# A change to a kernel

A Trainium2 kernel in Tile. Each change is traced through the code before it is run; then its result is given, and at the end why.

## The inputs

From the reference program:

~~~python
D_MODEL = 1024
BATCH = 1
SEQ = 256
DEPTH = 2
CTX_LEN = 256
GRID_W = 64
GLA_HEADS = 4
GLA_KEY = D_MODEL // 2
GLA_VAL = D_MODEL
GLA_DK = GLA_KEY // GLA_HEADS
GLA_DV = GLA_VAL // GLA_HEADS
GLA_GATE_RANK = 16
GLA_TAU = 16.0
GLA_CHUNK = 64
MLA_HEADS = D_MODEL // 128
MLA_Q_RANK = 3 * D_MODEL // 8
MLA_KV_RANK = D_MODEL // 4
MLA_NOPE = 128
MLA_ROPE = 64
MLA_V = 128
MLA_SCALE = (MLA_NOPE + MLA_ROPE) ** -0.5
ROPE_F = MLA_ROPE // 4
ROPE_BASE = 10000.0
Q_BLOCK = 128
CONV_CH = D_MODEL
CONV_WIDTH = 31
D_FF = 128 * ((8 * D_MODEL // 3 + 127) // 128)
FFN_CONV_WIDTH = 3
DN_ALPHA = (2.0 * DEPTH) ** 0.25
DN_BETA = (8.0 * DEPTH) ** -0.25
NORM_EPS = 1e-6
IN_SPLITS = (GLA_KEY, GLA_KEY, GLA_VAL, GLA_VAL, GLA_GATE_RANK, GLA_GATE_RANK,
             MLA_Q_RANK, MLA_KV_RANK, MLA_ROPE, 2 * CONV_CH, 3 * D_MODEL)
N_IN = sum(IN_SPLITS)
N_MIXERS = 4
HEAD_DIM = 64
N_HEADS = D_MODEL // HEAD_DIM
ROT_DIM = HEAD_DIM // 4
ROPE_THETA = 500000.0
N_HEADS_DIL = 8
def setup_inputs(seed=0):
    out = dict(first_inputs(seed))
    for name, value in second_inputs(seed + 1).items():
        if name != "x":
            out[name + "_2"] = value
    return out
def setup_inputs(seed=0):
    import zlib
    import numpy as np
    out = dict(_drawn_inputs(seed))
    spreads = {}
    factors = {'ctx': 7.696,
     'c_ctx': 4.781,
     'b_ada': 5.178,
     'b_in': 8.0,
     'gla_wa_f': 8.0,
     'gla_ba_f': 8.0,
     'gla_wa_b': 8.0,
     'gla_ba_b': 8.0,
     'gla_norm_g': 8.0,
     'mla_q_norm': 8.0,
     'mla_kv_norm': 8.0,
     'mla_wuq': 8.0,
     'mla_wukv': 3.214,
     'mla_wo': 2.933,
     'conv_db': 8.0,
     'conv_ln_g': 8.0,
     'conv_ln_b': 8.0,
     'ffn_db': 8.0,
     'g_ple_2': 7.563}
    for name, (base, spread) in spreads.items():
        noise = np.random.default_rng([zlib.crc32(name.encode()), seed]).standard_normal(out[name].shape)
        drawn = base * np.exp(spread * noise) if base else spread * noise
        out[name] = __import__('jax').numpy.asarray(drawn.astype(out[name].dtype))
    for name, factor in factors.items():
        out[name] = (out[name] * factor).astype(out[name].dtype)
    return out
~~~

## The kernel

This version passes the check below. Parts that the changes do not touch are left out, as marked.

~~~python
from contextlib import ExitStack
from fractions import Fraction
import numpy as np
import concourse.bass as bass
from concourse import mybir
F32 = mybir.dt.float32
F32R = mybir.dt.float32r
BF16 = mybir.dt.bfloat16
I32 = mybir.dt.int32
U8 = mybir.dt.uint8
ALU = mybir.AluOpType
AF = mybir.ActivationFunctionType
AX = mybir.AxisListType
PSUM = bass.MemoryType.PSUM
P = 128
D = 1024
NK = 8
TX = 256
T2 = 512
ALPHA = 4.0 ** 0.25
EPS = 1e-6
MLA_SCALE = 192.0 ** -0.5
FFC = 22
NEG = -1.0e30
CQ, CK, CV, CR = 0, 512, 1024, 2048
CAF, CAB, CMQ, CMKV, CMKR, CCONV, CGATE = 3072, 3088, 3104, 3488, 3744, 3808, 5856
def _fm(v):
    return np.asarray(v).reshape(-1, P).T
def _ws(w, width):
    k, m = w.shape
    return w.reshape(k // P, P, m // width, width).transpose(2, 1, 0, 3).reshape(m // width, P, -1)
def _as(w, kper, width):
    k, n = w.shape
    a = w.reshape(k // (P * kper), kper, P, n // width, width)
    return a.transpose(3, 0, 2, 1, 4).reshape(-1, P, kper * width)
def _pairs(a, b):
    k = a.shape[0]
    return np.stack([a.reshape(k, -1, P), b.reshape(k, -1, P)], axis=2).reshape(k, -1)
# ... lines 39 to 70 left out
_SMALL = {"b_in": (8928,), "conv_dw": (31, 1024), "conv_db": (1024,), "conv_ln_g": (1024,), "conv_ln_b": (1024,),
          "gla_norm_g": (1024,), "mla_q_norm": (384,), "mla_kv_norm": (256,), "ln1_g": (1024,), "ln1_b": (1024,),
          "ln2_g": (1024,), "ln2_b": (1024,), "ffn_dw": (3, 5632), "ffn_db": (5632,)}
_, OFF = _small({k: np.zeros(v, np.float32) for k, v in _SMALL.items()})
G2 = ["g_mix_pre", "g_mix_post", "g_ffn_pre", "g_ffn_post", "g_ple"]
def _consts():
# ... lines 77 to 104 left out
    c["k_lmask"] = m.reshape(P, -1)
    c["k_tri"] = np.concatenate([np.where(j >= i, -1.0, 0.0), -np.ones((P, P))], axis=1).astype(np.float32)
    c["k_sbm"] = np.concatenate([np.eye(P), np.where(j < i, 0.0, NEG)], axis=1).astype(np.float32)
    dm = np.full((P, 2, 3, TX), NEG)
# ... lines 109 to 125 left out
    def put(name, arr):
        o[name] = f(arr)
# ... lines 128 to 165 left out
    put("dv", np.concatenate([_as(wd[:, g, 2], 2, 512) for g in range(3)]))
    put("dlo", _ws(a["w_out_dil_2"][0], 256))
    for i in range(2):
        put(f"ffi{i}", _ws(a["w_ff_in_2"][i], P))
        put(f"ffo{i}", _ws(a["w_ff_out_2"][i], P))
        put(f"plg{i}", _ws(a["w_ple_gate_2"][i], P))
        put(f"ple{i}", _ws(a["w_ple_2"][i], 512))
    put("pT", np.stack([a["p_2"][i, 0].T.reshape(2, P, TX).transpose(1, 0, 2).reshape(P, 512) for i in range(2)]))
    put("g2", np.concatenate([_fm(a[n + "_2"][i]) for i in range(2) for n in G2], axis=1))
    put("pos", a["positions_2"].astype(np.int32).reshape(2, P).T)
    for k, v in _consts().items():
        put(k, v)
    return o
class Builder:
    HP = 100000
    CAT = ((1, 2), (2, 6))
    AAT = (0, 2, 4, 6)
    AM = 1
    AF = (8, 0)
    FILL = (((2, 2, 2), (2, 2, 2)), ((0, 0, 0), (0, 0, 0)))
    W2 = (4, 4)
    LP = 400
    CPM = 5
    GRP = 3
    GRO = 2
    CONVS = ((0, 1, 1, 1), (1, 1, 1, 1))
    PLB = 3
    ATB = 3
    def __init__(self, tc, I, out, dump=None, upto=None):
        self.tc, self.nc, self.I, self.out = tc, tc.nc, I, out
        self.dumps = dump or {}
        self.upto = upto
        self.n = 0
    def t(self, pool, shape, dt=F32, tag=None, bufs=None):
        self.n += 1
        kw = {}
        if bufs is not None:
            kw["bufs"] = bufs
        return pool.tile(shape, dt, name=f"{tag}_{self.n}", tag=tag, **kw)
    def chunks(self, pool, n, dt, tag, k=NK, bufs=None):
        return [self.t(pool, [P, n], dt, tag, bufs or k) for _ in range(k)]
    marks = None
    def mark(self, name):
        if self.marks is not None:
            self.marks.append((int(self.nc.get_next_instruction_name()[2:]), name))
    def dump(self, name, aps):
        if name in self.dumps:
            for c, ap in enumerate(aps):
                self.nc.gpsimd.dma_start(out=self.dumps[name][:, c, :], in_=ap)
    def tmp(self, n=512, tag="tmp", bufs=2):
        return self.t(self.tp, [P, self.tw], F32, tag, bufs)[:, :n]
    def mmps(self):
        return self.t(self.pmm, [P, 512], F32, "mm")
    def atps(self):
        return self.t(self.pat, [P, 512], F32, "at") if self.pat else self.mmps()
    def bigps(self):
        return self.t(self.pbig, [P, 1024], F32, "big")
    def col(self, n=4):
        return self.t(self.tp, [P, 8], F32, "col", 8)[:, :n]
    def split(self, hi, lo, src):
        self.nc.scalar.copy(out=hi, in_=src)
        self.nc.vector.tensor_tensor(out=lo, in0=src, in1=hi.bitcast(F32), op=ALU.subtract)
    def load(self, ap, width):
        nc = self.nc
        with self.tc.high_priority(self.HP):
            wf = self.t(self.wp, [P, 1024], F32, "wf", self.wb[0])
            nc.sync.dma_start(out=wf[:, :width], in_=ap)
            wh = self.t(self.wp, [P, 1024], F32R, "wh", self.wb[1])
            wl = self.t(self.wp, [P, 1024], F32R, "wl", self.wb[1])
            nc.scalar.copy(out=wh[:, :width], in_=wf[:, :width])
            nc.vector.tensor_tensor(out=wl[:, :width], in0=wf[:, :width], in1=wh[:, :width].bitcast(F32), op=ALU.subtract)
        return wh, wl
    def mm3(self, ps, a, b, first, last):
        mm = self.nc.tensor.matmul
        mm(ps, a[0], b[0], start=first, stop=False)
        mm(ps, a[0], b[1], start=False, stop=False)
        mm(ps, a[1], b[0], start=False, stop=last)
    def ws(self, ap, k, x, c0, c1, width=P, ps=None, k0=0, first=True, last=True):
        w = self.load(ap, k * width)
        m = min(width, P)
        outs = []
        for i in range(max(1, width // P)):
            p = ps if ps is not None else self.mmps()
            for kk in range(k):
                o = kk * width + i * P
                self.mm3(p[:m, : c1 - c0], (w[0][:, o:o + m], w[1][:, o:o + m]),
                         (x[0][k0 + kk][:, c0:c1], x[1][k0 + kk][:, c0:c1]), first and kk == 0, last and kk == k - 1)
            outs.append(p)
        return outs
    def wsg(self, aps, x, c0, c1, k=NK):
        ws = [self.load(ap, k * P) for ap in aps]
        ps = [self.mmps() for _ in aps]
        for kk in range(k):
            for p, w in zip(ps, ws):
                self.mm3(p[:, : c1 - c0], (w[0][:, kk * P:kk * P + P], w[1][:, kk * P:kk * P + P]),
                         (x[0][kk][:, c0:c1], x[1][kk][:, c0:c1]), kk == 0, kk == k - 1)
        return ps
    def wsl(self, aps, x, c0, c1, group):
        group = min(group, self.GRP)
        if group:
            yield from self.wsg(aps[:group], x, c0, c1)
        for ap in aps[group:]:
            yield self.ws(ap, NK, x, c0, c1)[0]
    def as_(self, name, base, nb, x, toks, n=512, kper=2):
        pss = [self.mmps() for _ in toks]
        for b in range(nb):
            w = self.load(self.I[name][base + b], kper * n)
            for ps, tk in zip(pss, toks):
                for kk in range(kper):
                    k = b * kper + kk
                    sl = slice(tk * P, tk * P + P)
                    self.mm3(ps[:, :n], (x[0][k][:, sl], x[1][k][:, sl]),
                             (w[0][:, kk * n:kk * n + n], w[1][:, kk * n:kk * n + n]), k == 0, k == nb * kper - 1)
        return pss
    @staticmethod
    def sub(ap, off, dims):
        return bass.AP(tensor=ap.tensor, offset=ap.offset + off, ap=[ap.ap[0]] + [list(d) for d in dims])
    def pin(self):
        return self.tc.keep_in_program_order(self.nc.scalar.preload_act_table_set("natural_log_exp_and_others"))
    def tokens(self, S, n, ones, ps, o):
        for j in range(n // P):
            self.nc.tensor.matmul(ps[:, o + j:o + j + 1], S[:, j * P:(j + 1) * P], ones, start=True, stop=True)
    def spread(self, cols, n):
        ps = self.atps()
        for j in range(n // P):
            self.nc.tensor.matmul(ps[:, j * P:(j + 1) * P], self.sub(cols, j, [[0, P]]), self.ident, start=True, stop=True)
        return ps
    def rsq(self, v, m):
        r = self.col(m)
        self.nc.gpsimd.tensor_tensor(out=r, in0=v, in1=self.mhalf[:, :m], op=ALU.pow)
        return r
    def rms_cols(self, S, n, ones):
        m = n // P
        ps = self.atps()
        self.tokens(S, n, ones, ps, 0)
        v = self.col(m)
        self.nc.vector.tensor_scalar(out=v, in0=ps[:, :m], scalar1=EPS, scalar2=None, op0=ALU.add)
        return self.rsq(v, m)
    def rms_bc(self, S, n, ones):
        return self.spread(self.rms_cols(S, n, ones), n)
    def sumsq(self, S, c, src, n, sq=None):
        nc = self.nc
        if c == 0:
            nc.scalar.activation(out=S, in_=src, func=AF.Square)
        else:
            sq = self.tmp(n, "sq") if sq is None else sq
            nc.scalar.activation(out=sq, in_=src, func=AF.Square)
            nc.vector.tensor_tensor(out=S, in0=S, in1=sq, op=ALU.add)
    def ln_start(self, pool, n):
        return [self.t(pool, [P, 512], F32, x, 1)[:, :n] for x in ("lnK", "lnS", "lnQ")]
    def ln_chunk(self, st, z, c, n, prev, sq=None):
        nc = self.nc
        K, S, Q = st
        if c == 0:
            ps = self.atps()
            nc.tensor.matmul(ps[:, :n], self.ones128, z, start=True, stop=True)
            nc.scalar.copy(out=K, in_=ps[:, :n])
        nc.vector.tensor_tensor(out=z, in0=z, in1=K, op=ALU.subtract)
        if c == 1:
            nc.vector.tensor_tensor(out=S, in0=prev, in1=z, op=ALU.add)
        elif c > 1:
            nc.vector.tensor_tensor(out=S, in0=S, in1=z, op=ALU.add)
        self.sumsq(Q, c, z, n, sq)
    def fill(self, n):
        for _ in range(n):
            self.ada_next()
    def ln_end(self, st, n, fill=(0, 0, 0)):
        nc = self.nc
        _, S, Q = st
        m = n // P
        self.fill(fill[0])
        ps = self.atps()
        self.tokens(S, n, self.one_1024, ps, 0)
        self.tokens(Q, n, self.one_1024, ps, m)
        mean = self.atps()
        nc.tensor.matmul(mean[:, :n], self.ones1024, S, start=True, stop=True)
        a, b, v = self.col(m), self.col(m), self.col(m)
        nc.vector.tensor_copy(out=a, in_=ps[:, :m])
        nc.vector.scalar_tensor_tensor(out=b, in0=a, scalar=-1.0, in1=a, op0=ALU.mult, op1=ALU.mult)
        nc.vector.scalar_tensor_tensor(out=v, in0=ps[:, m:2 * m], scalar=EPS, in1=b, op0=ALU.add, op1=ALU.add)
        r = self.rsq(v, m)
        self.fill(fill[1])
        r = self.spread(r, n)
        self.fill(fill[2])
        return mean, r
    def ln_apply(self, z, mean, r, n):
        nc = self.nc
        nc.vector.tensor_tensor(out=z, in0=z, in1=mean[:, :n], op=ALU.subtract)
        nc.vector.tensor_tensor(out=z, in0=z, in1=r[:, :n], op=ALU.mult)
    def ada_next(self):
        next(self.adas, None)
    def ada_start(self, half, pool):
        ps = self.mmps()
        for k in range(NK):
            wa = self.t(pool, [P, 1024], F32, "wa", 16)
            with self.tc.high_priority(self.HP):
                self.nc.sync.dma_start(out=wa, in_=self.I["ada0"][half, k])
            self.ada_mm(ps[:, :256], k, [wa[:, j * 256:j * 256 + 256] for j in range(4)])
        self.ada_end(ps, 2, 0, 0, half * 4)
    def ada_steps(self, l, which):
        ps = self.mmps()
        for k in range(NK):
            w = []
            for v in range(2):
                with self.tc.high_priority(self.HP):
                    wf = self.t(self.wp, [P, 1024], F32, "wf", self.wb[0])
                    self.nc.sync.dma_start(out=wf, in_=self.I["ada"][l, which + v, k])
                w += [wf[:, 0:512], wf[:, 512:1024]]
            self.ada_mm(ps, k, w)
            if k < NK - 1:
                yield
        self.ada_end(ps, 4, l, which, 0)
        yield
    def ada_mm(self, ps, k, w):
        for j in range(4):
            self.nc.tensor.matmul(ps[j * 32:j * 32 + 32], self.cf[:, k, :], w[j], start=k == 0, stop=k == NK - 1, skip_group_check=True)
    def ada_end(self, ps, nm, l, which, c0):
        nc = self.nc
        ms = self.tmp(nm * P, "sq")
        nc.scalar.copy(out=ms, in_=ps[:, :nm * P])
        pt = self.atps()
        for m in range(nm):
            nc.tensor.matmul(self.sub(pt, 2 * m, [[2 * nm, 4], [1, 2]]), ms[:, m * P:(m + 1) * P], self.sel, start=True, stop=True)
        for v in range(2):
            dst = self.mod[l][:, which + v, c0:c0 + 2 * nm, :]
            src = pt[:, v * 4 * nm:(v + 1) * 4 * nm].rearrange("p (c s) -> p c s", s=2)
            bias = self.sub(self.bada, l * 48 + (which + v) * 8 + c0, [[1, 2 * nm], [0, 2]])
            nc.vector.scalar_tensor_tensor(out=dst, in0=src, scalar=1.0 if which + v in (1, 4) else 0.0, in1=bias, op0=ALU.add, op1=ALU.add)
    def modcol(self, l, which, c, s):
        return self.mod[l][:, which, c, s:s + 1]
    def sm(self, l, name, c=0):
        o = OFF[name] + c
        return self.small[l][:, o:o + 1]
    def fold(self, l, which, lg, g, b):
        nc = self.nc
        f = self.t(self.cp, [P, 2, NK, 2], F32, "fold", 2)
        sc, sh = self.mod[l][:, which + 1], self.mod[l][:, which]
        gg = self.sub(self.small[lg], OFF[g], [[1, NK], [0, 2]])
        bb = self.sub(self.small[lg], OFF[b], [[1, NK], [0, 2]])
        nc.vector.tensor_tensor(out=f[:, 0], in0=sc, in1=gg, op=ALU.mult)
        nc.vector.tensor_tensor(out=f[:, 1], in0=sc, in1=bb, op=ALU.mult)
        nc.vector.tensor_tensor(out=f[:, 1], in0=f[:, 1], in1=sh, op=ALU.add)
        return f
    def affine(self, hi, lo, src, scale, bias, streams):
        nc = self.nc
        n = TX * streams
        v = self.tmp(n)
        for s in range(streams):
            sl = slice(s * TX, s * TX + TX)
            nc.scalar.activation(out=v[:, sl], in_=src[:, sl], func=AF.Identity, scale=scale(s), bias=bias(s))
        self.split(hi[:, :n], lo[:, :n], v)
    def conv_proj(self, l, h, cv, st, c, streams):
        nc = self.nc
        n = TX * streams
        pa = self.ws(self.I[f"wconv{l}"][2 * c], NK, h, 0, n)[0]
        yield
        self.mark(f"conv{l}")
        pg = self.ws(self.I[f"wconv{l}"][2 * c + 1], NK, h, 0, n)[0]
        sg = self.tmp(n, "ffu", 3)
        nc.scalar.activation(out=sg, in_=pg[:, :n], func=AF.Sigmoid, bias=self.sm(l, "b_conv", 8 + c), scale=1.0)
        u = self.t(self.cvp, [P, 512], F32, "cvu", 1)[:, :n]
        nc.vector.scalar_tensor_tensor(out=u, in0=pa[:, :n], scalar=self.sm(l, "b_conv", c), in1=sg, op0=ALU.add, op1=ALU.mult)
        yield u
    def conv_taps(self, l, u, cv, st, c, streams):
        nc = self.nc
        n = TX * streams
        y = cv[c]
        nc.vector.tensor_scalar(out=y, in0=u, scalar1=self.sm(l, "dw", c * 31 + 15), scalar2=self.sm(l, "db", c), op0=ALU.mult, op1=ALU.add)
        y2 = y.rearrange("p (s t) -> p s t", t=TX)
        u2 = u.rearrange("p (s t) -> p s t", t=TX)
        for k in range(31):
            d = k - 15
            if d == 0:
                continue
            lo, hi = max(0, -d), TX - max(0, d)
            nc.vector.scalar_tensor_tensor(out=y2[:, :, lo:hi], in0=u2[:, :, lo + d:hi + d], scalar=self.sm(l, "dw", c * 31 + k),
                                           in1=y2[:, :, lo:hi], op0=ALU.mult, op1=ALU.add)
        self.ln_chunk(st, y, c, n, cv[0], u)
    def conv_post(self, l, cv, st, streams):
        nc = self.nc
        n = TX * streams
        mean, r = self.ln_end(st, n)
        for c in range(NK):
            self.ln_apply(cv[c], mean, r, n)
        for c in range(NK):
            nc.scalar.activation(out=cv[c], in_=cv[c], func=AF.Silu, scale=self.sm(l, "cg", c), bias=self.sm(l, "cb", c))
    def gla_v(self, l, h, hd):
        nc = self.nc
        bv = self.tmp(256, "ffu", 3)
        nc.sync.dma_start(out=bv, in_=self.I[f"bv{l}"][:, hd * 256:hd * 256 + 256])
        v = self.t(self.gp, [P, 4, 256], F32, "v", 2)
        pss = [self.mmps() for _ in range(2)]
        for b in range(2):
            w = self.load(self.I[f"wv{l}"][hd * 2 + b], 1024)
            for tk in range(4):
                ps = pss[tk // 2][:, tk % 2 * 256:tk % 2 * 256 + 256]
                for kk in range(4):
                    k = b * 4 + kk
                    sl = slice(tk * P, tk * P + P)
                    wk = slice(kk * 256, kk * 256 + 256)
                    terms = ((h[0], w[0]), (h[0], w[1]), (h[1], w[0]))
                    for i, (x, y) in enumerate(terms):
                        nc.tensor.matmul(ps, x[k][:, sl], y[:, wk], start=tk % 2 == 0 and k == 0 and i == 0, stop=k == 7 and i == 2, skip_group_check=True)
        for j in range(2):
            nc.vector.tensor_tensor(out=v[:, 2 * j:2 * j + 2, :], in0=pss[j].rearrange("p (a b) -> p a b", a=2), in1=self.sub(bv, 0, [[0, 2], [1, 256]]), op=ALU.add)
        return v
    def gla_r(self, l, h, r, c, n):
        ps = self.ws(self.I[f"wr{l}"][c], NK, h, 0, n)[0]
        self.nc.scalar.activation(out=r[c], in_=ps[:, :n], func=AF.Silu, bias=self.sm(l, "b_r", c), scale=1.0)
    def gla_af(self, l, h, zt):
        nc = self.nc
        ps = self.ws(self.I[f"waf{l}"][0], NK, h, 0, T2, width=32)[0]
        nc.gpsimd.memset(zt[32:33, :], 1.0)
        nc.scalar.activation(out=zt[0:32, :], in_=ps[:32, :], func=AF.Identity, bias=self.small[l][0:32, OFF["b_af"]:OFF["b_af"] + 1], scale=1.0)
    def gla_qk(self, l, hd, pq, pk, need_ctx):
        nc = self.nc
        qk = self.t(self.gp, [P, 2, T2], F32, "qk", 2)
        nq = T2 if need_ctx else TX
        nc.vector.tensor_scalar(out=qk[:, 0, :nq], in0=pq[:, :nq], scalar1=self.sm(l, "b_q", hd), scalar2=128.0 ** -0.5, op0=ALU.add, op1=ALU.mult)
        nc.scalar.activation(out=qk[:, 1, :], in_=pk, func=AF.Identity, bias=self.sm(l, "b_k", hd), scale=1.0)
        return qk
    def gla_unit(self, l, hd, s, qk, zt, wga, full, pin):
        nc = self.nc
        sl = slice(s * TX, s * TX + TX)
        tot = self.t(self.gp, [P, 3, TX], F32, "tota", 2)
        zp = self.atps()
        for d in range(2):
            nc.tensor.matmul(zp[:, d * TX:(d + 1) * TX], wga[:, d, :], zt[:, sl], start=True, stop=True)
        zc = self.tmp(512)
        nc.vector.tensor_scalar(out=zc, in0=zp, scalar1=-40.0, scalar2=None, op0=ALU.max)
        with self.tc.issue_after(pin.ins):
# ... lines 497 to 502 left out
        if full:
            q2 = self.sub(qk, s * TX, [[0, 2], [1, TX]])
            nc.vector.tensor_tensor(out=pl[:, 0:2, :], in0=q2, in1=tot[:, 0:2, :], op=ALU.mult)
        nc.scalar.copy(out=pl[:, 2:4, :], in_=self.sub(qk, T2 + s * TX, [[0, 2], [1, TX]]))
        att = None
        if full:
            att = self.t(self.gp, [P, 2, 2, P], F32, "att", self.ATB)
            dg = self.sub(att, 0, [[3 * P, 2], [1, P]])
            ps = self.atps()
            for jc in range(2):
                c = slice(s * TX + jc * P, s * TX + jc * P + P)
                nc.tensor.matmul(ps[:, jc * P:(jc + 1) * P], qk[:, 1, c], qk[:, 0, c], start=True, stop=True)
            nc.vector.tensor_tensor(out=dg, in0=ps[:, 0:TX].rearrange("p (c i) -> p c i", c=2), in1=self.sub(self.eye2, 0, [[0, 2], [1, P]]), op=ALU.mult)
        for lv in range(8):
# ... lines 517 to 520 left out
            if full:
                ps = self.atps()
                if lv < 7:
                    ki = self.t(self.gp, [P, TX], F32, "ki", 2)
                    nc.scalar.copy(out=self.sub(ki, 0, [[2 * w, nb], [w, 2], [1, w]]), in_=kv)
                for jc in range(2):
                    if lv < 7:
# ... lines 528 to 550 left out
    def gla_units(self, l, hd, qk, zt, need_ctx):
        wga = self.t(self.gp, [33, 2, P], F32, "wga", 2)
        self.nc.sync.dma_start(out=wga, in_=self.I[f"wga{l}"][hd])
        pin = self.pin()
        c = self.gla_unit(l, hd, 1, qk, zt, wga, need_ctx, pin)
        x = self.gla_unit(l, hd, 0, qk, zt, wga, True, pin)
        return c, x
    def gla_finish(self, l, hd, units, v, r, need_ctx):
# ... lines 559 to 566 left out
        nc.scalar.copy(out=kt, in_=tp.rearrange("p (a b) -> p a b", a=4))
# ... lines 568 to 571 left out
        st = self.t(self.gp, [P, 2, 256], F32, "st", 1)
        nc.scalar.copy(out=st, in_=sp.rearrange("p (d e) -> p d e", d=2))
        n = T2 if need_ctx else TX
        po = []
        S = self.tmp(n, "S", 1)
# ... lines 577 to 593 left out
    def rope(self, x, perm, cos, sin):
        nc = self.nc
        ps = self.atps()
        nc.tensor.matmul(ps[:, :TX], perm, x, start=True, stop=True)
        u = self.tmp(TX)
        nc.vector.tensor_tensor(out=u, in0=ps[:, :TX], in1=sin, op=ALU.mult)
        nc.vector.tensor_tensor(out=x, in0=x, in1=cos, op=ALU.mult)
        nc.vector.tensor_tensor(out=x, in0=x, in1=u, op=ALU.add)
    def mla_latents(self, l, h, lat, lo, hi, pool=None):
# ... lines 603 to 605 left out
        ones, g = (self.one_384, "mqg") if q else (self.one_256, "mkg")
        us = []
        S = self.t(pool, [P, n], F32, "lS") if pool else self.tmp(n, "S", 1)
# ... lines 609 to 619 left out
    def mla_kr(self, l, h, kr):
        ps = self.ws(self.I[f"wmla{l}"][5], NK, h, 0, T2)[0]
        self.nc.scalar.activation(out=kr, in_=ps, func=AF.Identity, bias=self.sm(l, "b_mla", 5), scale=1.0)
        self.rope(kr[:, 0:TX], self.perm, self.axial[:, 0:TX], self.axial[:, TX:T2])
# ... lines 624 to 649 left out
        ps = self.ws(self.I[f"wuqr{l}"][p], 3, ql, 0, nq)[0]
        nc.scalar.copy(out=qr[:, :nq], in_=ps[:, :nq])
# ... lines 652 to 659 left out
    def mla_probs(self, pr_, kr, u):
        nc = self.nc
        e, s, qc = u
        (qns, qr), (kns, _) = pr_
        es = slice(e * 64, e * 64 + 64)
        k0, nk = (0, T2) if s == 0 else (TX, TX)
        q = slice(s * TX + qc * P, s * TX + qc * P + P)
        sc = self.atps()[:, :nk]
        nc.tensor.matmul(sc, qns[e][:, q], kns[e][:, k0:k0 + nk], start=True, stop=False)
        nc.tensor.matmul(sc, qr[es, q], kr[es, k0:k0 + nk], start=False, stop=True)
        return self.softmax(sc, nk, MLA_SCALE)
    def mla_values(self, pr_, p, u, pr, st, y, nq):
# ... lines 672 to 675 left out
        kc = nk // P
        if s == 0 and qc == 0:
            st["o"] = self.mmps()
        if qc == 0:
            st["pt"] = self.t(self.ap, [P, 4, TX], F32, "pt", 2)
        o, pt = st["o"], st["pt"]
        tp = self.atps()
        for c in range(kc):
            nc.tensor.transpose(tp[:, c * P:(c + 1) * P], pr[:, c * P:(c + 1) * P], self.ident)
        nc.vector.tensor_copy(out=pt[:, :kc, qc * P:(qc + 1) * P], in_=tp[:, :nk].rearrange("p (c i) -> p c i", i=P))
        if qc == 1:
            for c in range(kc):
                nc.tensor.matmul(o[:, s * TX:(s + 1) * TX], v[:, k0 // P + c, e * P:(e + 1) * P], pt[:, c, :], start=c == 0, stop=c == kc - 1)
            if s == nq // TX - 1:
                nc.scalar.copy(out=y[2 * p + e], in_=o[:, :nq])
    def mla(self, l, lat, kr, y, conv):
        nq = T2 if l == 0 else TX
        units = [(e, s, qc) for e in range(2) for s in range(nq // TX) for qc in range(2)]
        wait, st = [], {}
        def flush(n):
            while len(wait) > n:
                self.mla_values(*wait.pop(0), st, y, nq)
        for p in range(4):
# ... lines 699 to 702 left out
            for i, u in enumerate(units):
                pr = self.mla_probs(pr_, kr, u)
                flush(1)
                wait.append((pr_, p, u, pr))
                if l == 0 and i in self.AAT:
                    self.ada_next()
                if i in self.CAT[len(units) // 8]:
                    conv(self.CONVS[1][p])
                    self.mark(f"mla{l}")
        self.mark(f"mla{l}")
        flush(0)
    def softmax(self, sc, n, scale):
        nc = self.nc
        st = self.col(4)
        nc.vector.tensor_reduce(out=st[:, 0:1], in_=sc, axis=AX.X, op=ALU.max)
        nc.vector.tensor_scalar(out=st[:, 1:2], in0=st[:, 0:1], scalar1=-scale, scalar2=None, op0=ALU.mult)
        pr = self.tmp(n, "ffu", 3)
        nc.scalar.activation(out=pr, in_=sc, func=AF.Exp, bias=st[:, 1:2], scale=scale, accum_out=st[:, 2:3])
        nc.vector.reciprocal(out=st[:, 3:4], in_=st[:, 2:3])
        nc.vector.tensor_scalar(out=pr, in0=pr, scalar1=st[:, 3:4], scalar2=None, op0=ALU.mult)
        return pr
    def merge(self, l, b, name, h, y, mg, n, first, hook):
        nc = self.nc
        for m in range(NK):
            pg = self.ws(self.I[f"wgate{l}"][b * 8 + m], NK, h, 0, n)[0]
            sg = self.tmp(n)
            nc.scalar.activation(out=sg, in_=pg[:, :n], func=AF.Sigmoid, bias=self.sm(l, "b_gate", b * 8 + m), scale=1.0)
            hook(m)
            if l == 0 and m < self.AM:
                self.ada_next()
            pw = self.ws(self.I[f"{name}{l}"][m], NK, y, 0, n)[0]
            if first:
                nc.vector.tensor_tensor(out=mg[m], in0=pw[:, :n], in1=sg, op=ALU.mult)
            else:
                nc.vector.tensor_tensor(out=sg, in0=pw[:, :n], in1=sg, op=ALU.mult)
                nc.vector.tensor_tensor(out=mg[m], in0=mg[m], in1=sg, op=ALU.add)
    def splitall(self, pool, src, n):
        hi = self.chunks(pool, n, F32R, "yh", bufs=11)
        lo = self.chunks(pool, n, F32R, "yl", bufs=11)
        for c in range(NK):
            self.split(hi[c], lo[c], src[c])
        return hi, lo
    def gated(self, l, ps, c, which, streams):
        u = self.tmp(TX * streams)
        for s in range(streams):
            sl = slice(s * TX, s * TX + TX)
            self.nc.scalar.activation(out=u[:, sl], in_=ps[:, sl], func=AF.Identity, scale=self.modcol(l, which, c, s))
        return u
    def layer(self, l, x_src, h):
        nc, tc = self.nc, self.tc
        ns = 2 if l == 0 else 1
        n = TX * ns
        ctx = l == 0
        lp = ExitStack()
        yp = lp.enter_context(tc.tile_pool(name=f"y{l}", bufs=1))
        sm = self.t(yp, [P, self.I["small"].shape[2]], F32, "small")
        nc.sync.dma_start(out=sm, in_=self.I["small"][l])
        self.small[l] = sm
        cv = self.chunks(yp, n, F32, "M")
        r = self.chunks(yp, n, F32, "R")
        cs = ExitStack()
        self.cvp = cs.enter_context(tc.tile_pool(name=f"cv{l}", bufs=1, side="right"))
        cst = self.ln_start(self.tp, n)
        left = list(range(NK))
        def conv_steps():
            for c in left:
                self.mark(f"conv{l}")
                for u in self.conv_proj(l, h, cv, cst, c, ns):
                    if u is None:
                        yield
                with tc.high_priority(-self.LP):
                    self.conv_taps(l, u, cv, cst, c, ns)
                yield
        steps = conv_steps()
        def conv(n=2):
            for _ in range(n):
                next(steps, None)
        lq = ExitStack()
        lk = ExitStack()
        kp = lk.enter_context(tc.tile_pool(name=f"kv{l}", bufs=1, side="right"))
        lat = [[None] * 3 + self.chunks(kp, T2, F32R, f"lat{x}", 2) for x in "hl"]
        kr = self.t(kp, [P, T2], F32, "kr")
        with tc.tile_pool(name=f"gla{l}", bufs=1) as self.gp:
# ... lines 786 to 789 left out
            def qk(hd):
                self.mark(f"glap{l}")
                pq = self.ws(self.I[f"wqk{l}"][2 * hd], NK, h, 0, nq)[0]
                pk = self.ws(self.I[f"wqk{l}"][2 * hd + 1], NK, h, 0, T2)[0]
                return self.gla_qk(l, hd, pq, pk, ctx)
            def units(hd, q):
                self.mark(f"gla{l}")
                return self.gla_units(l, hd, q, zt, ctx)
            def vv(hd):
                self.mark(f"glap{l}")
                return self.gla_v(l, h, hd)
            def fin(hd, u, v):
                self.mark(f"glaf{l}")
                self.gla_finish(l, hd, u, v, r, ctx)
            def rr(*cs_):
                self.mark(f"glap{l}")
                for c in cs_:
                    self.gla_r(l, h, r, c, n)
# ... lines 808 to 823 left out
        ys = lq.enter_context(tc.tile_pool(name=f"ym{l}", bufs=1))
        ym = self.chunks(ys, n, F32, "ym")
        with tc.tile_pool(name=f"lat{l}", bufs=1) as ap:
# ... lines 827 to 830 left out
            with tc.tile_pool(name=f"ls{l}", bufs=1) as sp:
                self.mla_latents(l, h, lat, 0, 3, sp)
            with tc.tile_pool(name=f"mla{l}", bufs=1) as self.ap:
# ... lines 834 to 836 left out
        ysp = lq.enter_context(tc.tile_pool(name=f"ys{l}", bufs=1))
# ... lines 838 to 841 left out
        def convs(m):
            if m % 3 == 1:
                conv()
                self.mark(f"mergeg{l}")
        def post(m):
            if m == self.CPM:
                self.mark(f"convpost{l}")
                self.conv_post(l, cv, cst, ns)
                self.mark(f"mergem{l}")
        self.merge(l, 0, "wo_gla", h, y, mg, n, True, convs)
        self.mark(f"splitm{l}")
        y = self.splitall(ysp, ym, n)
        self.mark(f"mergem{l}")
        self.merge(l, 1, "wo_mla", h, y, mg, n, False, post)
        self.dump(f"yconv{l}", cv)
        cs.close()
        self.mark(f"splitc{l}")
        y = self.splitall(ysp, cv, n)
        self.mark(f"mergec{l}")
        self.merge(l, 2, "wo_conv", h, y, mg, n, False, lambda m: None)
        self.mark(f"wout{l}")
        y = self.splitall(ysp, mg, n)
        z = self.chunks(yp, n, F32, "R")
        st = self.ln_start(self.tp, n)
        for c, ps in enumerate(self.wsl([self.I[f"wout{l}"][c] for c in range(NK)], y, 0, n, 4)):
            u = self.gated(l, ps, c, 2, ns)
            nc.vector.scalar_tensor_tensor(out=z[c], in0=x_src(c), scalar=ALPHA, in1=u, op0=ALU.mult, op1=ALU.add)
            self.ln_chunk(st, z[c], c, n, z[0])
        lq.close()
        if l == 1:
            self.xs.close()
        self.mark(f"ln1_{l}")
        mean, rs = self.ln_end(st, n, self.FILL[l][0])
        f = self.fold(l, 3, l, "l1g", "l1b")
        h2 = self.new_h()
        for c in range(NK):
            self.ln_apply(z[c], mean, rs, n)
            self.affine(h2[0][c], h2[1][c], z[c], lambda s: f[:, 0, c, s:s + 1], lambda s: f[:, 1, c, s:s + 1], ns)
        for c in range(NK):
            nc.scalar.activation(out=z[c], in_=z[c], func=AF.Identity, scale=self.sm(l, "l1g", c), bias=self.sm(l, "l1b", c))
        self.dump(f"x1_{l}", z)
        zz = self.chunks(yp, n, F32, "M")
        st = self.ln_start(self.tp, n)
        step = 8 if l == 0 else 11
        with tc.tile_pool(name=f"ff{l}", bufs=1) as fp:
            parts = [(a, min(a + step, FFC)) for a in range(0, FFC, step)]
            hid = {}
            def up(i):
                a, b = parts[i]
                k = b - a
                hd = (self.chunks(fp, n, F32R, "fh", k, 2 * step), self.chunks(fp, n, F32R, "fl", k, 2 * step))
                hid[i] = hd
                gen = self.wsl([self.I[f"wup{l}"][j] for j in range(2 * a, 2 * b)], h2, 0, n, 4 if i == 0 else 0)
                for j in range(a, b):
                    uv = []
                    for q in range(2):
                        ps = next(gen)
                        if l == 0 and j % 8 < self.AF[0] and q:
                            self.ada_next()
                        c = q * 22 + j
                        u = self.tmp(n, "ffu", 3)
                        nc.scalar.activation(out=u, in_=ps[:, :n], func=AF.Identity, scale=self.sm(l, "fdw", c * 3 + 1), bias=self.sm(l, "fdb", c))
                        u2 = u.rearrange("p (s t) -> p s t", t=TX)
                        p2 = ps[:, :n].rearrange("p (s t) -> p s t", t=TX)
                        for k, o, i0 in ((0, slice(1, TX), slice(0, TX - 1)), (2, slice(0, TX - 1), slice(1, TX))):
                            nc.vector.scalar_tensor_tensor(out=u2[:, :, o], in0=p2[:, :, i0], scalar=self.sm(l, "fdw", c * 3 + k),
                                                           in1=u2[:, :, o], op0=ALU.mult, op1=ALU.add)
                        uv.append(u)
                    nc.scalar.activation(out=uv[0], in_=uv[0], func=AF.Silu)
                    nc.vector.tensor_tensor(out=uv[1], in0=uv[0], in1=uv[1], op=ALU.mult)
                    self.split(hd[0][j - a], hd[1][j - a], uv[1])
            def down(i):
                a, b = parts[i]
                for c in range(NK):
                    ps = self.mmps()
                    for k0 in range(a, b, 8):
                        k1 = min(k0 + 8, b)
                        self.ws(self.I[f"wdn{l}"][c][:, k0 * P:k1 * P], k1 - k0, hid[i], 0, n, ps=ps, k0=k0 - a, first=k0 == a, last=k1 == b)
                    if l == 0 and c < self.AF[1]:
                        self.ada_next()
                    u = self.gated(l, ps, c, 5, ns)
                    if i == 0:
                        nc.vector.scalar_tensor_tensor(out=zz[c], in0=z[c], scalar=ALPHA, in1=u, op0=ALU.mult, op1=ALU.add)
                    else:
                        nc.vector.tensor_tensor(out=zz[c], in0=zz[c], in1=u, op=ALU.add)
                    if i == len(parts) - 1:
                        self.ln_chunk(st, zz[c], c, n, zz[0])
            self.mark(f"ffn{l}")
            up(0)
            for i in range(len(parts)):
                if i + 1 < len(parts):
                    up(i + 1)
                down(i)
        self.mark(f"ln2_{l}")
        mean, rs = self.ln_end(st, n, self.FILL[l][1])
        xs = self.xs if l == 0 else self.es
        xp = xs.enter_context(tc.tile_pool(name=f"x{l}", bufs=1, side="right"))
        out_x = self.chunks(xp, TX, F32, "x")
        h3 = None
        if l == 0:
            f = self.fold(1, 0, 0, "l2g", "l2b")
            h3 = self.new_h()
            for c in range(NK):
                self.ln_apply(zz[c], mean, rs, n)
                self.affine(h3[0][c], h3[1][c], zz[c], lambda s: f[:, 0, c, s:s + 1], lambda s: f[:, 1, c, s:s + 1], 2)
            for c in range(NK):
                nc.scalar.activation(out=out_x[c], in_=zz[c][:, :TX], func=AF.Identity, scale=self.sm(l, "l2g", c), bias=self.sm(l, "l2b", c))
        else:
            self.hp, self.hw = self.es.enter_context(tc.tile_pool(name="u", bufs=1, side="right")), TX
            u, S = h3 = self.new_h(), self.stat()
            for c in range(NK):
                self.ln_apply(zz[c], mean, rs, n)
                nc.scalar.activation(out=out_x[c], in_=zz[c], func=AF.Identity, scale=self.sm(l, "l2g", c), bias=self.sm(l, "l2b", c))
                self.enter(out_x, 0, S, u, c)
        self.dump(f"x2_{l}", out_x)
        lp.close()
        return h3, out_x
    def gcol(self, g, c):
        return self.g2[:, g * 8 + c:g * 8 + c + 1]
    def enter(self, hx, g, S, u, c):
        nc = self.nc
        nc.scalar.activation(out=u[0][c], in_=hx[c], func=AF.Copy, scale=self.gcol(g, c))
        nc.vector.scalar_tensor_tensor(out=u[1][c], in0=hx[c], scalar=self.gcol(g, c), in1=u[0][c].bitcast(F32), op0=ALU.mult, op1=ALU.subtract)
        self.sumsq(S, c, hx[c], TX)
    def factor(self, S):
        cols = self.rms_cols(S, TX, self.one_1024)
        ps = self.spread(cols, TX)
        r = self.t(self.tp, [P, TX], F32, "fac", 1)
        self.nc.scalar.copy(out=r, in_=ps[:, :TX])
        return cols, r
    def post(self, hx, g, yt, rs, c):
        nc = self.nc
        u = yt[c]
        nc.vector.scalar_tensor_tensor(out=u, in0=u, scalar=self.gcol(g, c), in1=rs[:, :TX], op0=ALU.mult, op1=ALU.mult)
        nc.vector.tensor_tensor(out=hx[c], in0=hx[c], in1=u, op=ALU.add)
    def take(self, yt, c, ps, S, scale=None):
        nc = self.nc
        if scale is None:
            nc.scalar.copy(out=yt[c], in_=ps[:, :TX])
        else:
            nc.vector.tensor_tensor(out=yt[c], in0=ps[:, :TX], in1=scale, op=ALU.mult)
        self.sumsq(S, c, yt[c], TX)
    def new_h(self):
        k = NK if self.hw == T2 else 2 * NK
        return self.chunks(self.hp, self.hw, F32R, "hh", bufs=k), self.chunks(self.hp, self.hw, F32R, "hl", bufs=k)
    def stat(self):
        return self.t(self.hp, [P, TX], F32, "S2", 2)
    def sb_mixer(self, u, o, S):
# ... lines 990 to 993 left out
        def qk(c):
            nonlocal fac
            q = self.t(self.mp, [P, TX], F32, "sq_", 3)
            k = self.t(self.mp, [P, TX], F32, "sk_", 3)
            pq = next(gen)
            if fac is None:
                fac = self.factor(S)
            nc.vector.scalar_tensor_tensor(out=q, in0=pq[:, :TX], scalar=0.125, in1=fac[1], op0=ALU.mult, op1=ALU.mult)
            nc.vector.tensor_tensor(out=k, in0=next(gen)[:, :TX], in1=fac[1], op=ALU.mult)
            return q, k
        def scores(q, k):
            n = TX + P
            zz = self.bigps()
            z = zz.rearrange("p (e t) -> p e t", e=2)
            for e in range(2):
                nc.tensor.matmul(self.sub(zz, e * 512, [[TX, 2], [1, P]]), self.sbm[:, 0:P], self.sub(self.sbm, P, [[0, 2], [1, P]]),
                                 start=True, stop=False, skip_group_check=True)
            for e in range(2):
                es = slice(e * 64, e * 64 + 64)
# ... lines 1013 to 1029 left out
        def values(c, a):
            po = self.atps()
            for kc in range(2):
                for e in range(2):
                    es = slice(e * 64, e * 64 + 64)
                    vs = slice(c * P + e * 64, c * P + e * 64 + 64)
                    if kc == 0:
                        nc.tensor.matmul(po[es, 0:TX], v[:, 0, vs], a[:, e, 0:TX], start=True, stop=False, skip_group_check=True)
                    else:
                        nc.tensor.matmul(po[es, P:TX], v[:, 1, vs], a[:, e, TX:TX + P], start=False, stop=True, skip_group_check=True)
            self.split(o[0][c], o[1][c], po[:, :TX])
        q0 = qk(0)
        pin = self.pin()
        prev = [(0, scores(*q0)), (1, scores(*qk(1)))]
# ... lines 1044 to 1052 left out
    def angles(self):
        nc = self.nc
        V = nc.vector
        with self.tc.tile_pool(name="ang", bufs=1) as p:
# ... lines 1057 to 1111 left out
        def proj(qk, j):
            nonlocal fac
            x = qk[:, j // 2, j % 2, :]
            ps = next(gen)
            if fac is None:
                fac = self.factor(S)
            if j % 2 == 0:
                nc.vector.scalar_tensor_tensor(out=x, in0=ps[:, :TX], scalar=0.125, in1=fac[1], op0=ALU.mult, op1=ALU.mult)
            else:
                nc.vector.tensor_tensor(out=x, in0=ps[:, :TX], in1=fac[1], op=ALU.mult)
            self.rope(x, self.dperm, cos, sin)
# ... lines 1123 to 1185 left out
    def block2(self, i, hx, u, S):
        nc, tc = self.nc, self.tc
        gi = i * 5
        I = self.I
        with tc.tile_pool(name=f"b{i}", bufs=1) as bp:
# ... lines 1191 to 1194 left out
            ob = op.enter_context(tc.tile_pool(name=f"o{i}", bufs=1))
# ... lines 1196 to 1202 left out
            with tc.tile_pool(name=f"m{i}", bufs=1) as self.mp:
# ... lines 1204 to 1228 left out
            with tc.tile_pool(name=f"f{i}", bufs=1) as fp:
# ... lines 1230 to 1277 left out
    def build(self):
# ... lines 1279 to 1281 left out
        pool = lambda name, **k: es.enter_context(tc.tile_pool(name=name, bufs=1, **k))
        cp = self.cp = pool("const")
        self.pmm = es.enter_context(tc.tile_pool(name="pmm", bufs=4, space=PSUM))
        pat = ExitStack()
        self.pat = pat.enter_context(tc.tile_pool(name="pat", bufs=4, space=PSUM))
        hs = ExitStack()
        self.wp, self.wb = hs.enter_context(tc.tile_pool(name="w", bufs=1)), (4, 3)
        self.hp, self.hw = hs.enter_context(tc.tile_pool(name="h", bufs=1)), T2
        self.tp, self.tw = hs.enter_context(tc.tile_pool(name="tp", bufs=1)), T2
        def const(name, dt, key):
            a = I[key]
            tl = self.t(cp, list(a.shape), dt, name)
            if dt in (U8, BF16):
                with tc.tile_pool(name=f"{name}_f", bufs=1) as fp:
                    tf = self.t(fp, list(a.shape), F32, name)
                    nc.sync.dma_start(out=tf, in_=a)
                    nc.vector.tensor_copy(out=tl, in_=tf)
            else:
                nc.sync.dma_start(out=tl, in_=a)
            return tl
        def ones(rows, cols, v, name):
            tl = self.t(cp, [rows, cols], F32, name)
            nc.gpsimd.memset(tl, v)
            return tl
# ... lines 1306 to 1311 left out
        self.one_1024 = ones(P, 1, 1.0 / 1024, "one_1024")
        self.one_384 = ones(P, 1, 1.0 / 384, "one_384")
        self.one_256 = ones(P, 1, 1.0 / 256, "one_256")
        self.ones1024 = ones(P, P, 1.0 / 1024, "ones1024")
        self.ones128 = ones(P, P, 1.0 / 128, "ones128")
# ... lines 1317 to 1327 left out
        with tc.tile_pool(name="start", bufs=1, side="right") as sp:
            def half(i):
                self.ada_start(i, sp)
                for c in range(i * 4, i * 4 + 4):
                    x = self.t(sp, [P, T2], F32, "x", 8)
                    with tc.high_priority(self.HP):
                        nc.sync.dma_start(out=x, in_=I["xT"][c])
                    self.affine(h[0][c], h[1][c], x, lambda s: self.modcol(0, 1, c, s), lambda s: self.modcol(0, 0, c, s), 2)
            half(0)
            half(1)
        def xt(c):
            x = self.tmp(T2, "ffu", 3)
            nc.sync.dma_start(out=x, in_=I["xT"][c])
            return x
# ... lines 1342 to 1358 left out
        (u, S), hx2 = self.layer(1, lambda c: hx[c], h)
# ... lines 1360 to 1379 left out
        self.pbig = es.enter_context(tc.tile_pool(name="pbig", bufs=2, space=PSUM))
# ... lines 1381 to 1383 left out
def kernel(**inputs):
# ... lines 1385 to 1389 left out
    ins = {n: nc.dram_tensor(n, a.shape, mybir.dt.from_np(a.dtype), kind="ExternalInput").ap() for n, a in arrays.items()}
    out = nc.dram_tensor("out", (P, NK, TX), F32, kind="ExternalOutput").ap()
# ... lines 1392 to 1397 left out
~~~

## The check

Each version is built for the chip and then run in the instruction-level simulator with its race detector on. The run must end, and the outputs must be finite and agree with the reference within bounds. A version can fail by a data race, a semaphore race, a deadlock, NaN or inf, wrong values, a read of memory that it has not written, or a refusal by the build. The simulator fills memory that was never written with NaN and refuses most reads of bytes that still belong to an earlier tile. Tile gives a tile its slot at its first write; tiles of one tag take their slots in the order in which the code first writes them, while other ready work may be reordered; a deadlock over slots is found when the kernel is built.

## Change 1, to the kernel above

~~~diff
--- before.py
+++ after.py
@@ -181,8 +181,8 @@
     CAT = ((1, 2), (2, 6))
     AAT = (0, 2, 4, 6)
     AM = 1
-    AF = (8, 0)
-    FILL = (((2, 2, 2), (2, 2, 2)), ((0, 0, 0), (0, 0, 0)))
+    AF = (5, 0)
+    FILL = (((2, 0, 0), (2, 0, 0)), ((0, 0, 0), (0, 0, 0)))
     W2 = (4, 4)
     LP = 400
     CPM = 5
@@ -282,9 +282,9 @@
         return bass.AP(tensor=ap.tensor, offset=ap.offset + off, ap=[ap.ap[0]] + [list(d) for d in dims])
     def pin(self):
         return self.tc.keep_in_program_order(self.nc.scalar.preload_act_table_set("natural_log_exp_and_others"))
-    def tokens(self, S, n, ones, ps, o):
+    def tokens(self, S, n, ones, ps, first=True, last=True):
         for j in range(n // P):
-            self.nc.tensor.matmul(ps[:, o + j:o + j + 1], S[:, j * P:(j + 1) * P], ones, start=True, stop=True)
+            self.nc.tensor.matmul(ps[:, j:j + 1], S[:, j * P:(j + 1) * P], ones, start=first and j == 0, stop=last, skip_group_check=True)
     def spread(self, cols, n):
         ps = self.atps()
         for j in range(n // P):
@@ -297,7 +297,7 @@
     def rms_cols(self, S, n, ones):
         m = n // P
         ps = self.atps()
-        self.tokens(S, n, ones, ps, 0)
+        self.tokens(S, n, ones, ps)
         v = self.col(m)
         self.nc.vector.tensor_scalar(out=v, in0=ps[:, :m], scalar1=EPS, scalar2=None, op0=ALU.add)
         return self.rsq(v, m)
@@ -313,14 +313,21 @@
             nc.vector.tensor_tensor(out=S, in0=S, in1=sq, op=ALU.add)
     def ln_start(self, pool, n):
         return [self.t(pool, [P, 512], F32, x, 1)[:, :n] for x in ("lnK", "lnS", "lnQ")]
-    def ln_chunk(self, st, z, c, n, prev, sq=None):
-        nc = self.nc
-        K, S, Q = st
-        if c == 0:
-            ps = self.atps()
-            nc.tensor.matmul(ps[:, :n], self.ones128, z, start=True, stop=True)
-            nc.scalar.copy(out=K, in_=ps[:, :n])
-        nc.vector.tensor_tensor(out=z, in0=z, in1=K, op=ALU.subtract)
+    def ln_shift(self, st, z, n):
+        nc = self.nc
+        ps = self.atps()
+        nc.tensor.matmul(ps[:, :n], self.ones128, z, start=True, stop=True)
+        nc.scalar.copy(out=st[0], in_=ps[:, :n])
+    def ln_off(self, st, z):
+        self.nc.vector.tensor_tensor(out=z, in0=z, in1=st[0], op=ALU.subtract)
+    def ln_sums(self, st, z, c, n, prev, sq=None):
+        nc = self.nc
+        K, S, Q = st[:3]
+        if c == NK - 1:
+            sq = self.tmp(n, "sq") if sq is None else sq
+            nc.scalar.activation(out=sq, in_=z, func=AF.Square)
+            st += [z, sq]
+            return
         if c == 1:
             nc.vector.tensor_tensor(out=S, in0=prev, in1=z, op=ALU.add)
         elif c > 1:
@@ -331,18 +338,20 @@
             self.ada_next()
     def ln_end(self, st, n, fill=(0, 0, 0)):
         nc = self.nc
-        _, S, Q = st
+        _, S, Q, z, sq = st
         m = n // P
         self.fill(fill[0])
-        ps = self.atps()
-        self.tokens(S, n, self.one_1024, ps, 0)
-        self.tokens(Q, n, self.one_1024, ps, m)
+        pss, psq = self.atps(), self.atps()
+        self.tokens(S, n, self.one_1024, pss, True, False)
+        self.tokens(Q, n, self.one_1024, psq, True, False)
+        self.tokens(z, n, self.one_1024, pss, False, True)
+        self.tokens(sq, n, self.one_1024, psq, False, True)
         mean = self.atps()
-        nc.tensor.matmul(mean[:, :n], self.ones1024, S, start=True, stop=True)
-        a, b, v = self.col(m), self.col(m), self.col(m)
-        nc.vector.tensor_copy(out=a, in_=ps[:, :m])
-        nc.vector.scalar_tensor_tensor(out=b, in0=a, scalar=-1.0, in1=a, op0=ALU.mult, op1=ALU.mult)
-        nc.vector.scalar_tensor_tensor(out=v, in0=ps[:, m:2 * m], scalar=EPS, in1=b, op0=ALU.add, op1=ALU.add)
+        nc.tensor.matmul(mean[:, :n], self.ones1024, S, start=True, stop=False)
+        nc.tensor.matmul(mean[:, :n], self.ones1024, z, start=False, stop=True)
+        b, v = self.col(m), self.col(m)
+        nc.scalar.activation(out=b, in_=pss[:, :m], func=AF.Square)
+        nc.vector.scalar_tensor_tensor(out=v, in0=psq[:, :m], scalar=EPS, in1=b, op0=ALU.add, op1=ALU.subtract)
         r = self.rsq(v, m)
         self.fill(fill[1])
         r = self.spread(r, n)
@@ -440,7 +449,10 @@
             lo, hi = max(0, -d), TX - max(0, d)
             nc.vector.scalar_tensor_tensor(out=y2[:, :, lo:hi], in0=u2[:, :, lo + d:hi + d], scalar=self.sm(l, "dw", c * 31 + k),
                                            in1=y2[:, :, lo:hi], op0=ALU.mult, op1=ALU.add)
-        self.ln_chunk(st, y, c, n, cv[0], u)
+        if c == 0:
+            self.ln_shift(st, y, n)
+        self.ln_off(st, y)
+        self.ln_sums(st, y, c, n, cv[0], u)
     def conv_post(self, l, cv, st, streams):
         nc = self.nc
         n = TX * streams
@@ -748,6 +760,10 @@
             sl = slice(s * TX, s * TX + TX)
             self.nc.scalar.activation(out=u[:, sl], in_=ps[:, sl], func=AF.Identity, scale=self.modcol(l, which, c, s))
         return u
+    def resid(self, l, z, ps, c, which, streams):
+        for s in range(streams):
+            sl = slice(s * TX, s * TX + TX)
+            self.nc.vector.scalar_tensor_tensor(out=z[c][:, sl], in0=ps[:, sl], scalar=self.modcol(l, which, c, s), in1=z[c][:, sl], op0=ALU.mult, op1=ALU.add)
     def layer(self, l, x_src, h):
         nc, tc = self.nc, self.tc
         ns = 2 if l == 0 else 1
@@ -864,9 +880,15 @@
         z = self.chunks(yp, n, F32, "R")
         st = self.ln_start(self.tp, n)
         for c, ps in enumerate(self.wsl([self.I[f"wout{l}"][c] for c in range(NK)], y, 0, n, 4)):
-            u = self.gated(l, ps, c, 2, ns)
-            nc.vector.scalar_tensor_tensor(out=z[c], in0=x_src(c), scalar=ALPHA, in1=u, op0=ALU.mult, op1=ALU.add)
-            self.ln_chunk(st, z[c], c, n, z[0])
+            if c == 0:
+                nc.vector.tensor_scalar(out=z[0], in0=x_src(0), scalar1=ALPHA, scalar2=None, op0=ALU.mult)
+            self.resid(l, z, ps, c, 2, ns)
+            if c == 0:
+                self.ln_shift(st, z[0], n)
+                self.ln_off(st, z[0])
+                for e in range(1, NK):
+                    nc.vector.scalar_tensor_tensor(out=z[e], in0=x_src(e), scalar=ALPHA, in1=st[0], op0=ALU.mult, op1=ALU.subtract)
+            self.ln_sums(st, z[c], c, n, z[0])
         lq.close()
         if l == 1:
             self.xs.close()
@@ -919,13 +941,19 @@
                         self.ws(self.I[f"wdn{l}"][c][:, k0 * P:k1 * P], k1 - k0, hid[i], 0, n, ps=ps, k0=k0 - a, first=k0 == a, last=k1 == b)
                     if l == 0 and c < self.AF[1]:
                         self.ada_next()
-                    u = self.gated(l, ps, c, 5, ns)
                     if i == 0:
+                        u = self.gated(l, ps, c, 5, ns)
                         nc.vector.scalar_tensor_tensor(out=zz[c], in0=z[c], scalar=ALPHA, in1=u, op0=ALU.mult, op1=ALU.add)
+                    elif i < len(parts) - 1:
+                        u = self.gated(l, ps, c, 5, ns)
+                        nc.vector.tensor_tensor(out=zz[c], in0=zz[c], in1=u, op=ALU.add)
                     else:
-                        nc.vector.tensor_tensor(out=zz[c], in0=zz[c], in1=u, op=ALU.add)
-                    if i == len(parts) - 1:
-                        self.ln_chunk(st, zz[c], c, n, zz[0])
+                        self.resid(l, zz, ps, c, 5, ns)
+                        if c == 0:
+                            self.ln_shift(st, zz[0], n)
+                            for e in range(NK):
+                                self.ln_off(st, zz[e])
+                        self.ln_sums(st, zz[c], c, n, zz[0])
             self.mark(f"ffn{l}")
             up(0)
             for i in range(len(parts)):
~~~

### Trace

1. The diff in order.
- `AF` goes to (5, 0) and `FILL` to 2 steps per layer-0 `ln_end`. This alters the pace of `adas`, which uses tag "mm" across steps, "wf", "sq" and `mod`.
- `tokens` drops the offset `o`. Only column 0 of the first call carries `start`. `rms_cols` follows.
- `ln_chunk` becomes `ln_shift`, `ln_off` and `ln_sums`. Chunk 7 is no longer added into S and Q; its z and its square are appended to `st`.
- `ln_end` uses two "at" tiles, `pss` and `psq`, and accumulates two inputs into each and into `mean`.
- `conv_taps` calls the three new functions, with `u` as the square buffer.
- `resid` is new: a Vector op reading PSUM and updating z in place, per stream.
- The wout loop pre-fills z[1..7] at c = 0. The last part of `down` shifts all of `zz` at c = 0.

2. Do PSUM bits make the new `tokens` sum correctly? With n = 512, `pss` receives four columns. For S, j = 0 has `start=first and j == 0` true, and j = 1, 2, 3 have it false. The Trainium skill's PSUM page says a first_mm matmul clears the bits of the whole bank over the quadrants it writes, and a matmul without it overwrites where the bit is clear. Each output covers 128 partitions, so all four quadrants are cleared. Columns 1 to 3 overwrite and set their bits. The call for z has `first` False, so every column adds to a set bit. The result is sum(S) + sum(z), divided by 1024.

3. Can column 1 run before column 0 and lose its bit? All four write one bank of one tile, so Tile keeps their code order on the TensorE queue. Matmuls start and complete in program order. The z matmul on column j overlaps the S matmul on column j, so it follows it. `psq` is a separate "at" tile and hence a separate bank, so its `start` cannot clear bits of `pss`. For `rms_cols`, the defaults give start on j = 0 and none on the later columns, and all columns come out as plain overwrites.

4. `ln_sums`, c by c. At c = 0, Q = z0² and S is not written. At c = 1, S = prev + z1 with prev the shifted chunk 0. For c = 2..6, S and Q add. At c = 7, `st += [z, sq]` extends the caller's own list in place, since `ln_start` returns a list. `ln_end` unpacks `_, S, Q, z, sq`, five items. `mean` gets S with start, then z without it: all eight chunks. The variance is `psq + EPS - b` with b = Square(pss), the former expression with the sign moved. The Vector op has one PSUM input, and the ACT op reads PSUM and writes an SBUF column.

5. Does the square of chunk 7 survive until `ln_end`? In conv, `sq=u` is tag "cvu" with one buffer. Chunk 7 is last, so no later `cvu` is written. `conv_post` runs at m == 5 of the second merge, before `cs.close()`. The taps read `u` before the Square overwrites it, an ordinary write after read. For wout and down, `sq` is tag "sq" with two buffers: one held, the other free for `ms` in `ada_end` during `fill[0]`. No third is wanted before `tokens(sq…)` frees the first.

6. Are four "at" slots enough in `ln_end`? First writes go `pss`, `psq`, `mean`, then the tile in `spread`. That is 4 of 4, with the `ln_shift` tile already copied to K. `pss` and `psq` are released after b and v. `fill[1]` and `fill[2]` are now 0, so no `pt` tile comes between. No cycle remains.

7. wout loop, layer 0. c = 0: z[0] = ALPHA·x0; `resid` adds gate·ps on [0:256] and [256:512]; K comes from z[0]; z[0] -= K; then for e = 1..7, z[e] = ALPHA·x_e − K. c = 1: `resid` adds to z[1], which is written already. c = 7 is the same. Every chunk is shifted by K exactly once. First writes of tag "R" run 0..7 in order, and `r` belongs to finished work. `x_src` for layer 0 draws "ffu" with 3 buffers, each read once, so seven loads rotate. For layer 1, `self.xs.close()` stays after the loop.

8. Can the wout wait cycle through "mm"? `wsl` takes min(4, 3) = 3 slots, and an open `ada_steps` tile holds the fourth. The fourth weight strip waits for ps 0, whose `resid` needs only x_src(0) and `mod`. ps 1 waits for K, which needs z[0] and an "at" slot. Neither waits for a later "mm" tile.

9. The last part of `down`. Layer 0 has parts (0,8), (8,16), (16,22); layer 1 has (0,11), (11,22). So `i == 0` writes every zz[c] before the last part. At c = 0 of the last part, zz[0] is completed, K is taken, and `ln_off` runs on zz[0..7], the other seven still partial. Later `resid` adds the rest. Addition commutes, so each final chunk is full value − K. Chunks 1..6 enter S and Q only after their `resid`, and chunk 7 goes to `st` only after its own.

10. `resid` operands: `ps` in PSUM, z in SBUF, and a [P,1] fp32 scalar, all starting at partition 0. There is one PSUM tensor input, and an exact in-place overlap on the same columns. In the two-input form no two-port mode enters. That is legal.

11. Ada pacing. Each `ada_steps` takes 8 `next` calls. The pairs other than (0,0) are (0,2), (0,4), (1,0), (1,2), (1,4): 40 steps if listed so. Printed calls before wout: mla 4 × 4 = 16 and merges 3, total 19. `modcol(0,2)` needs 8. After the fill, 21: `fold(0,3)` needs 16 and `modcol(0,5)` 16. In `up`, j % 8 < 5 holds for 15 of the 22 j, giving 36, then 38 after the second fill. `fold(1,0)` needs 24. All layer-0 reads are covered.

12. Is (1,4) finished? On the printed calls, 38 is two short of 40; formerly 53 sufficed. Layer 1 reads `modcol(1,5)` and makes no calls. Calls in the unprinted GLA block, or a draining loop in the unprinted part of `build` around the layer-0 call, would decide this, and the list of `adas` is itself unprinted. This stays an open risk, not a shown fault.

13. Does holding the ada tile longer starve "mm"? One ada tile or another is now open in `up` and `down` of all parts. `up(0)` needs three besides it, later strips one, `down` one. That makes at most 4 in total.

14. Left-out callers: `gla_finish` and `mla_latents` might call `tokens` directly with the old offset. The printed helper `rms_cols` was adapted, and nothing printed calls the old form.

15. Weighing. The riskiest new access is the accumulation of z onto S columns started by only one `start`, closed by the whole-bank clearing of bits together with in-order matmuls. The step budget is the chief uncertainty, since an unfinished (1,4) would mean unwritten `mod`. No printed line shows a failure, so the forecast is that the version should pass.

Verdict before the run: it passes the check (chance of passing: 73 in 100).

### Result

The version read memory that it had not written, or went out of bounds.

~~~text
RuntimeError: Attempt to read data for sbuf tensor mod1_12_94 (id: 17) accessed memory that's uninitialized
~~~

## Trying a fix

Step 12 found it: `mod1_12_94` is the layer-1 `mod` tile, and the printed calls end at 38 of 40. The part for (1,4) is then never written by `ada_end`. `AF = (5, 0)` and the shorter `FILL` set it off; more calls in `up` supply the missing steps.

~~~diff
--- before.py
+++ after.py
@@ -182,5 +182,5 @@
     AAT = (0, 2, 4, 6)
     AM = 1
-    AF = (5, 0)
+    AF = (7, 0)
     FILL = (((2, 0, 0), (2, 0, 0)), ((0, 0, 0), (0, 0, 0)))
     W2 = (4, 4)
~~~

In `up`, j % 8 < 7 holds for 7 + 7 + 6 = 20 values of j. The count goes 19, 21, 41, so all 40 steps, if the unprinted list holds those five pairs, end before the second `ln_end`; its two calls find nothing left. The pace in `up` stays below the original 8, which fitted the slots. The remaining risks are a longer list and a fault later in layer 1 that the failed read hid. Chance of passing: 87 in 100.

The patched version passed the check.

The patched version passed, which bears out the shortfall; the order of the unprinted list of `adas` and its length stay unseen, and no chip run was made. The patch cures the fault by emitting the missing steps, and adds no wait for order's sake. It gives up two of the three units cut from `AF[0]` and keeps the shorter `FILL`. Raising the second layer-0 fill from 2 to 4 would also reach 40 by count, untested.

## Why change 1 failed

The deciding rule comes from the code: a value exists only if its generator is advanced as far as the write, and `next(self.adas, None)` reports no shortfall. Before the change 53 printed calls, against 40 steps, protected the layer-1 reads. By the code a chip would be harmed too, because layer 1 would scale by bytes nobody computed; not run.

The trace in hindsight. Step 12 had the fault in hand: "38 is two short of 40". It then called this "an open risk, not a shown fault", allowing for extra calls or a drain that nothing printed shows. The constants `AAT`, `AM`, `AF` and `FILL` pace the printed calls, every one is gated on layer 0 or zero in layer 1, and this diff cuts two of those constants. A demand of 40 follows from the printed reads of `mod`, whatever order `adas` has.

Step 12 also named only `modcol(1,5)`; `fold(1, 3, …)` reads index 4 earlier, in `fold(l, 3, l, "l1g", "l1b")`. Step 15's "No printed line shows a failure" gives no weight to the count made three steps earlier, and its choice of riskiest access, the shared `start`, was not where the run failed.

To carry over. When a change lowers how often a generator is advanced, count the calls left against the steps its last consumer needs. Treat a printed shortfall as the likely fault unless there is evidence of calls that make it up.
